# A change to a kernel

A Trainium2 kernel in raw Bass. Each change is traced through the code before it is run; then its result is given, and at the end why.

## The inputs

From the reference program:

~~~python
D_MODEL = 1024
BATCH = 1
SEQ = 2048
DEPTH = 2
DEC_BATCH = 8
DEC_SEQ = 8
PAST_LEN = 2048
PAGE_SIZE = 128
HEAD_DIM = 64
D_MIX = D_MODEL
H_SB = 6
H_DSA = 6
H_DSA_KV = 2
D_SB = H_SB * HEAD_DIM
D_DSA = H_DSA * HEAD_DIM
D_CONV = D_MIX - D_SB - D_DSA
D_DSA_KV = H_DSA_KV * HEAD_DIM
CONV_W = 3
N_IDX_HEADS = 8
IDX_DIM = 64
TOPK_MAX = 256
Q_BLOCK = 128
ROPE_THETA = 10000.0
LN_EPS = 1e-5
DN_ALPHA = (2 * DEPTH) ** 0.25
DN_BETA = (8 * DEPTH) ** -0.25
IN_SPLITS = (D_CONV, D_CONV, D_CONV, D_CONV,
             D_SB, D_SB, D_SB, D_SB,
             D_DSA, D_DSA_KV, D_DSA_KV, D_DSA,
             N_IDX_HEADS * IDX_DIM, IDX_DIM, N_IDX_HEADS)
D_IN = sum(IN_SPLITS)
kernel_name = 'hymba_conv_stickbreak_dsa_step'
_drawn_inputs = setup_inputs
def setup_inputs(seed: int = 0) -> dict:
    key = jax.random.key(seed)
    ks = jax.random.split(key, 12)
    n_pages = PAST_LEN // PAGE_SIZE
    n_used = DEC_BATCH * n_pages
    n_pool = n_used + n_used // 4
    f32 = jnp.float32
    x_prompt = jax.random.normal(ks[0], (BATCH, SEQ, D_MODEL), f32)
    x_sample = jax.random.normal(ks[1], (DEC_BATCH, DEC_SEQ, D_MODEL), f32)
    cache_sb_kv = jax.random.normal(ks[2], (DEPTH, n_pool, PAGE_SIZE, 2, H_SB, HEAD_DIM), f32)
    cache_dsa_kv = jax.random.normal(ks[3], (DEPTH, n_pool, PAGE_SIZE, 2, H_DSA_KV, HEAD_DIM), f32)
    cache_dsa_kidx = jax.random.normal(ks[4], (DEPTH, n_pool, PAGE_SIZE, IDX_DIM), f32)
    state_conv = jax.random.normal(ks[5], (DEPTH, DEC_BATCH, CONV_W - 1, D_CONV), f32)
    page_table = jax.random.permutation(ks[6], n_pool)[:n_used].reshape(DEC_BATCH, n_pages).astype(jnp.int32)
    w_in = jax.random.normal(ks[7], (DEPTH, D_MODEL, D_IN), f32) * D_MODEL ** -0.5
    conv_w = jax.random.normal(ks[8], (DEPTH, CONV_W, D_CONV), f32) * CONV_W ** -0.5
    w_out = jax.random.normal(ks[9], (DEPTH, D_MIX, D_MODEL), f32) * (D_MIX ** -0.5 * DN_BETA)
    ln_g = 1.0 + 0.02 * jax.random.normal(ks[10], (DEPTH, D_MODEL), f32)
    ln_b = 0.02 * jax.random.normal(ks[11], (DEPTH, D_MODEL), f32)
    return {'x_prompt': x_prompt, 'x_sample': x_sample,
            'cache_sb_kv': cache_sb_kv, 'cache_dsa_kv': cache_dsa_kv,
            'cache_dsa_kidx': cache_dsa_kidx, 'state_conv': state_conv,
            'page_table': page_table,
            'w_in': w_in, 'conv_w': conv_w, 'w_out': w_out, 'ln_g': ln_g, 'ln_b': ln_b}
def setup_inputs(seed=0):
    import zlib
    import numpy as np
    out = dict(_drawn_inputs(seed))
    spreads = {}
    factors = {'cache_dsa_kv': 3.023, 'cache_dsa_kidx': 3.227}
    for name, (base, spread) in spreads.items():
        noise = np.random.default_rng([zlib.crc32(name.encode()), seed]).standard_normal(out[name].shape)
        drawn = base * np.exp(spread * noise) if base else spread * noise
        out[name] = jnp.asarray(drawn.astype(out[name].dtype))
    for name, factor in factors.items():
        out[name] = (out[name] * factor).astype(out[name].dtype)
    return out
~~~

## The kernel

This version passes the check below. Parts that the changes do not touch are left out, as marked.

~~~python
from contextlib import ExitStack
import concourse.bass as bass
from concourse import mybir
ALU = mybir.AluOpType
ACT = mybir.ActivationFunctionType
F32 = mybir.dt.float32
I32 = mybir.dt.int32
AX_X = mybir.AxisListType.X
ds = bass.ds
P = 128
D = 1024
KC = D // P
DEPTH = 2
SEQ = 2048
NT = SEQ // P
NB, NQ = 8, 8
NS = NB * NQ
ROWS = SEQ + NS
N_POOL = 160
NPG = 16
HD = 64
HSB, HDSA, HKV, HIDX = 6, 6, 2, 8
# ... lines 23 to 27 left out
CB, CC, CH, CG = 0, 256, 512, 768
SQ, SK, SV, SG = 1024, 1408, 1792, 2176
DQ, DK, DV, DG = 2560, 2944, 3072, 3200
IQ, IK, IW = 3584, 4096, 4160
DIN = 4168
NCH = -(-DIN // 512)
FREE = 512
# ... lines 35 to 40 left out
NKEY = SEQ + NQ
SPG = NPG + 1
SC_OFF = [64 * t * (t + 1) for t in range(NT + 1)]
def build(nc, ins, outs):
    (x_prompt, x_sample, sb_kv, dsa_kv, dsa_kidx, state_conv, page_table, w_in, conv_w, w_out,
     ln_g, ln_b, rope_cs) = ins
    (y_prompt, y_sample, p_sb, p_dsa, p_ki, p_conv, s_sb, s_dsa, s_ki, s_conv) = outs
    XS = nc.dram_tensor("xs", (ROWS, D), F32).ap()
    HS = nc.dram_tensor("hs", (NS, DIN), F32).ap()
    US = nc.dram_tensor("us", (DEPTH, NB, 2 + NQ, 256), F32).ap()
    YS = nc.dram_tensor("ys", (NS, 768), F32).ap()
    QTD = nc.dram_tensor("stick_qT", (384, SEQ), F32).ap()
    KTD = nc.dram_tensor("stick_kT", (384, SEQ), F32).ap()
    SGD = nc.dram_tensor("stick_gateT", (384, SEQ), F32).ap()
    DQD = nc.dram_tensor("sparse_qT", (384, SEQ), F32).ap()
    DKD = nc.dram_tensor("sparse_kT", (P, SEQ), F32).ap()
    DGD = nc.dram_tensor("sparse_gateT", (384, SEQ), F32).ap()
    YTD = nc.dram_tensor("mixT", (D, SEQ), F32).ap()
    SCD = nc.dram_tensor("sample_scores", (NS, NKEY), F32).ap()
    SBD = nc.dram_tensor("sample_bias", (NS, NKEY), F32).ap()
    sb_pool = sb_kv.rearrange("l n p a h d -> l n p (a h d)")
    dsa_pool = dsa_kv.rearrange("l n p a h d -> l n p (a h d)")
    p_sb_r = p_sb.rearrange("l b t a h d -> l (b t) (a h d)")
    p_dsa_r = p_dsa.rearrange("l b t a h d -> l (b t) (a h d)")
    p_ki_r = p_ki.rearrange("l b t d -> l (b t) d")
    s_sb_r = s_sb.rearrange("l b t a h d -> l (b t) (a h d)")
    s_dsa_r = s_dsa.rearrange("l b t a h d -> l (b t) (a h d)")
    s_ki_r = s_ki.rearrange("l b t d -> l (b t) d")
    ctx = ExitStack()
    with ctx:
        def raw_sem(name):
            return ctx.enter_context(nc.semaphore(name))
        credited, credit = [], {}
        def sem(name, ring=1):
            s = raw_sem(name)
            credited.append((s, ring))
            credit[s.name] = ring
            return s
# ... lines 79 to 84 left out
        newbias = ctx.enter_context(nc.sbuf_tensor("newbias", [P, HSB * NQ], F32))
        hsel = ctx.enter_context(nc.sbuf_tensor("hsel", [NS, NQ], F32))
        pages = ctx.enter_context(nc.sbuf_tensor("pages", [1, NB * NPG], I32))
        ARENA = 52500
# ... lines 89 to 96 stand in the diff
                return arena[:, at[0] - n:at[0]]
            return carve
        s_bar, s_near = raw_sem("barrier"), raw_sem("wait_passed")
        def at(s, count):
            return count + credit[s.name]
# ... lines 102 to 107 left out
        s_one, s_init = raw_sem("consts_set"), raw_sem("start_copied")
# ... lines 109 to 113 left out
        def x_rows(l, t):
            if l:
                return XS[t * P:t * P + rows_of(t), :]
            return x_prompt[0, t * P:(t + 1) * P, :] if t < NT else x_sample.rearrange("b t d -> (b t) d")
# ... lines 118 to 142 left out
        SCW, XTC = SC_OFF[NT], ROWS
        W_AT = SCW + NKEY + 1 + 130
# ... lines 145 to 148 left out
        carve = carver()
# ... lines 150 to 152 left out
        xn = [arena[:, SCW + D * v:SCW + D * v + D] for v in range(2)]
        xT = carve(KC * XTC).rearrange("p (c t) -> p c t", c=KC)
        cs = carve(17 * HD).rearrange("p (t d) -> p t d", t=17)
        W1 = carve(KC * 584).rearrange("p (c n) -> p c n", c=KC)
# ... lines 157 to 161 left out
        s_w1, s_cs = sem("w_index_loaded"), sem("rope_table_loaded")
        s_x = sems("x_loaded", 2)
        s_ff, s_fe = sems("transposed_in_psum", 2), sems("transposed_in_sbuf", 2)
# ... lines 165 to 174 left out
        FILLS = [("x", 0)]
# ... lines 176 to 180 left out
        NF = len(FILLS)
        XFILL = [FILLS.index(("x", t)) for t in range(NT + 1)]
# ... lines 183 to 185 left out
        KS_EXTRA = 3
# ... lines 187 to 201 stand in the diff
                    sp.wait_ge(s_rp, at(s_rp, 6 * (l * 17 + d + 1)))
# ... lines 203 to 331 left out
        def index_gpsimd(pool, l):
# ... lines 333 to 354 left out
            for t in range(NT - 3, NT):
# ... lines 356 to 362 stand in the diff
        xqT, xsel = carve(NS), carve(NQ)
        xr = [carve(FREE) for _ in range(2)]
        xs_row = carve(NKEY)
# ... lines 366 to 387 left out
        def sindex_sync(sp, l):
            def load(b, u):
                n = l * NB + b
                if not (isinstance(b, int) and b < 2):
                    sp.wait_ge(s_xqe, at(s_xqe, n - 1))
                    sp.sem_inc(s_near, 1)
                    sp.wait_ge(s_xsel, at(s_xsel, n - 1))
                    sp.sem_inc(s_near, 1)
                r0 = b * NQ
                sample_keys_load(sp, l, b, u, 0)
                sp.dma_start(xk[u][0:NQ, NPG, :], HS[ds(r0, NQ), IK:IK + HD]).then_inc(s_xk[u], 16)
                sp.dma_start(xq[u][0:NS, :], HS[ds(r0, NQ), IQ:IK].rearrange("q (h d) -> h q d", h=HIDX)).then_inc(s_xq[u], 16)
                sp.dma_start(xw[u][0:NS, 0:1], HS[ds(r0, NQ), IW:DIN].rearrange("q h -> h q"),
                             allow_slow_non_contiguous=True).then_inc(s_xq[u], 16)
            def store(b):
                n = l * NB + b
                sp.wait_ge(s_xm, at(s_xm, n + 1))
                sp.sem_inc(s_near, 1)
                sp.dma_start(SCD[ds(b * NQ, NQ), :], xs_row[0:NQ, :]).then_inc(s_xst, 16)
# ... lines 407 to 412 stand in the diff
                load(2 * i + 2, 0)
                store(2 * i + 1)
            load(NB - 1, 1)
            store(NB - 2)
# ... lines 417 to 498 left out
        carve = carver()
        sc, scs, sel_state = scores_region(carve)
        carve(KC * XTC)
        cs = carve(17 * HD).rearrange("p (t d) -> p t d", t=17)
        W2 = [carve(KC * FREE).rearrange("p (c n) -> p c n", c=KC) for _ in range(2)]
        NHB = 4
# ... lines 505 to 514 left out
        CHUNKS = ("sk", "c0", "c1", "dq", "dkv", "sv", "sq", "sg", "dg")
        WD = {"sk": 384, "c0": 512, "c1": 512, "dq": 384, "dkv": 256, "sv": 384, "sq": 384, "sg": 384, "dg": 384}
        COL = {"sk": SK, "dq": DQ, "dkv": DK, "sv": SV, "sq": SQ, "sg": SG, "dg": DG}
        PERM = ("dq", "dg")
        PUNITS = []
# ... lines 520 to 525 left out
        NPU = len(PUNITS)
        UFIRST = {name: [u[0] for u in PUNITS].index(name) for name in CHUNKS}
        NTB = {"sk": 3, "dq": 3, "dkv": 1}
        TRU = [i for i, (name, kind, t, _) in enumerate(PUNITS) if name in NTB and t < NT]
        NTR = len(TRU)
# ... lines 531 to 546 left out
        PSTEPS, PSTORED = [0], [[0] * NHB]
# ... lines 548 to 554 left out
        s_w2 = sems("w_chunk_loaded", 2)
        s_cw, s_pcv = sem("conv_weights_loaded"), sem("conv_state_stored")
        s_pm, s_pe, s_pp = sem("h_in_psum"), sem("h_in_sbuf", 4), sem("h_pool_steps")
        s_hs = sems("h_stored", NHB)
        s_tp, s_te2, s_ts = sem("rows_transposed"), sem("rowsT_in_sbuf", 2), sems("rowsT_stored", 2)
# ... lines 560 to 562 left out
        NBIT = 31
        NSTAT = 1 + 4 * NSEL
        TLAG = 2
        def rows_of(t):
# ... lines 567 to 591 stand in the diff
            def store(i):
                name, kind, t, j = PUNITS[i]
                h, st = hb[i % NHB], s_hs[i % NHB]
                if kind == "F" and name in ("c0", "c1"):
# ... lines 596 to 633 left out
                elif t == NT:
                    sp.dma_start(HS[:, COL[name]:COL[name] + 384], h[0:NS, 0:384]).then_inc(st, 16)
            for i in range(NPU + TLAG):
                if i < NPU:
# ... lines 638 to 645 stand in the diff
                    w = NTB[name] * P
                    dst = {"sk": KTD, "dq": DQD, "dkv": DKD}[name].rearrange("(b p) t -> p b t", p=P)
                    sp.wait_ge(s_te2, at(s_te2, l * NTR + n + 1))
                    sp.dma_start(dst[:, :, t * P:(t + 1) * P], tb[n % 2][:, 0:w].rearrange("p (b t) -> p b t", t=P)).then_inc(s_ts[n % 2], 16)
# ... lines 650 to 764 left out
        NCOUNT = (NBIT + 1) * NSEL
        NSTEP = 3 + 3 * NBIT
        s_rej = sem("rejected_counts")
        def select_vector(dve, l):
# ... lines 769 to 806 left out
            for j, t in enumerate(SELTILES):
# ... lines 808 to 815 left out
                dve.wait_ge(s_sel, at(s_sel, b + 4 + 4 * j))
# ... lines 817 to 835 stand in the diff
        s_bs1, s_bd = sem("stick_scanned", 6), sem("value_steps_ready")
        s_b1 = sem("carry_column_set")
        s_bt, s_bc, s_bv = sem("productsT_in_psum", 3), sem("productsT_in_sbuf", 1), sem("products_applied", 2)
        s_by = sem("stick_y_gated", 2)
# ... lines 840 to 846 left out
        DIAGS = [0]
# ... lines 848 to 878 stand in the diff
        def pair_loaded(l, p, loads):
            return 16 * loads * (l * PUSES[p % 2] + p // 2 + 1)
        def stick_tensor(pe, l):
            L0 = l * NSU
            for n in range(NSU + VL):
# ... lines 884 to 895 left out
                if 0 <= n - TL < NSU:
                    m = n - TL
                    w = chunk_width(m)
# ... lines 899 to 905 stand in the diff
                        for b in range(w // P):
                            k = nc.tensor.transpose(bank[4 + h][:, b * P:(b + 1) * P], stay[m % 3][:, h, FREE - w + b * P:FREE - w + (b + 1) * P], ident[:])
                    k.then_inc(s_bt, 1)
                if 0 <= n - VL:
                    m = n - VL
                    p, t, c = SUNITS[m]
                    w = chunk_width(m)
# ... lines 913 to 919 stand in the diff
                        for h in range(2):
                            a = h * HD
                            k = nc.tensor.matmul(bank[6 + g % 2][a:a + HD, 0:P], bdV[p % 2][:, kt, a:a + HD], stayT[m % 2][:, h, b * P:(b + 1) * P],
                                                 start=(diagonal(m) and b == 0), stop=(c == 0 and b == w // P - 1), skip_group_check=True)
                    k.then_inc(s_bv, 1)
        def stick_scalar(act, l):
            L0 = l * NSU
            for n in range(NSU + TL):
# ... lines 928 to 941 left out
                if 0 <= n - TL:
# ... lines 943 to 946 left out
                    nc.scalar.copy(stayT[m % 2][:, :, 0:w], psum[:, 4 * FREE:6 * FREE].rearrange("p (h k) -> p h k", h=2)[:, :, 0:w]).then_inc(s_bc, 1)
        def stick_gpsimd(pool, l):
            L0 = l * NSU
            for u in range(3):
# ... lines 951 to 973 stand in the diff
        def stick_vector(dve, l):
            L0 = l * NSU
            bias_end(NT)
            dve.wait_ge(s_b1, at(s_b1, 3 * (l + 1)))
            for n in range(NSU + GL):
# ... lines 979 to 995 left out
                if n >= GL and SUNITS[n - GL][2] == 0:
# ... lines 997 to 1000 left out
                    dve.wait_ge(s_bgl[p % 2], at(s_bgl[p % 2], pair_loaded(l, p, 1)))
                    dve.wait_ge(s_blc, at(s_blc, 3 * l + p + 1))
                    dve.wait_ge(s_bys[g // 4 % 2], at(s_bys[g // 4 % 2], 16 * (l * 6 + g // 8)))
                    nc.vector.scalar_tensor_tensor(byo[g // 4 % 2][:, t % 4 * P:(t % 4 + 1) * P], bank[6 + g % 2][:, 0:P], bVlT[p % 2][:, t:t + 1],
# ... lines 1005 to 1014 stand in the diff
        nm = [carve(2) for _ in range(2)]
        rs, ri = ([carve(2) for _ in range(4)] for _ in range(2))
        DJOBS = [(t, c) for t in range(NT) for c in range(3)]
        NDJ = len(DJOBS)
        DUNITS = [(e, k) for e, (t, c) in enumerate(DJOBS) for k in range(t // 4 + 1)]
        NDU = len(DUNITS)
        DFIRST = [DUNITS.index((e, 0)) for e in range(NDJ)] + [NDU]
        s_dk, s_dv = sem("d_keys_loaded"), sem("d_values_loaded")
        s_dq, s_dys = sems("d_queries_loaded", 2), sems("d_y_stored", 2)
        s_dz, s_db = sem("logits_in_psum"), sem("logits_biased", 4)
        s_dm, s_dx, s_de = sem("maximum_ready"), sem("minus_maximum_ready", 2), sem("exp_logits_ready", 8)
        s_dr, s_dn = sem("sum_inverted", 4), sem("p_normalised", 8)
# ... lines 1027 to 1049 stand in the diff
            U0, J0 = l * NDU, l * NDJ
            pe.wait_ge(s_dk, at(s_dk, 16 * (l + 1)))
            for e in range(NDJ + DL):
# ... lines 1053 to 1094 left out
        def sparse_scalar(act, l):
            U0, J0 = l * NDU, l * NDJ
            for e in range(NDJ + DL):
# ... lines 1098 to 1105 left out
                if e < NDJ:
                    w = (DJOBS[e][0] + 1) * P
                    act.wait_ge(s_dx, at(s_dx, J0 + e + 1))
                    for g in range(2):
                        nc.scalar.activation(lg[e % 4][:, g, 0:w], lg[e % 4][:, g, 0:w], ACT.Exp, bias=nm[e % 2][:, g:g + 1],
# ... lines 1111 to 1121 stand in the diff
                if e < NDJ:
                    t, c = DJOBS[e]
                    if e >= 4:
                        dve.wait_ge(s_dt, at(s_dt, U0 + DFIRST[e - 3]))
# ... lines 1126 to 1143 left out
                if e >= DL + 1:
# ... lines 1145 to 1147 left out
                    dve.wait_ge(s_dav, at(s_dav, U0 + DFIRST[f + 1]))
                    dve.wait_ge(s_dq[q % 2], at(s_dq[q % 2], 32 * (2 * l + q // 2 + 1)))
                    dve.wait_ge(s_dys[q % 2], at(s_dys[q % 2], 16 * (2 * l + q // 2)))
                    nc.vector.tensor_tensor(dyo[q % 2][:, c, t % 4 * P:(t % 4 + 1) * P], bank[6 + f % 2][:, 0:P],
# ... lines 1152 to 1169 stand in the diff
        s_akf, s_ake = sems("a_kT_in_psum", 2), sems("a_kT_in_sbuf", 2)
# ... lines 1171 to 1175 left out
        s_amx, s_ap, s_ayb, s_ayc = sem("a_maximum_steps"), sem("a_exp_logits_ready"), sem("a_yb_in_psum"), sem("a_yc_in_psum")
        s_aye, s_ays = sem("a_y_in_sbuf"), sem("a_y_stored")
        s_amx2 = sem("a_sum_inverted")
        def by_two(eng, body):
# ... lines 1180 to 1204 stand in the diff
                sp.sem_inc(s_near, 1)
                for h in range(HSB):
                    rows = slice(h * NQ, (h + 1) * NQ)
# ... lines 1208 to 1216 stand in the diff
                load(2 * i + 2, 0)
# ... lines 1218 to 1234 stand in the diff
                m = l * (NB // 2) + i
                pe.wait_ge(s_aq[u], at(s_aq[u], 16 * NAQ * (m + 1)))
                pe.wait_ge(s_aqe, at(s_aqe, n))
                pe.sem_inc(s_near, 1)
# ... lines 1239 to 1335 left out
        def sattn_vector(dve, l):
            def body(b, u, i):
# ... lines 1338 to 1370 left out
                nc.vector.reciprocal(ari[0:HQ], ars[0:HQ]).then_inc(s_amx2, 1)
                dve.wait_ge(s_ayb, at(s_ayb, n + 1))
                dve.wait_ge(s_ayc, at(s_ayc, n + 1))
                dve.wait_ge(s_ays, at(s_ays, 16 * 12 * n))
# ... lines 1375 to 1390 stand in the diff
        s_otf, s_ote = sems("o_sample_in_psum", 2), sems("o_sample_in_sbuf", 2)
        s_omm, s_ore = sems("o_in_psum", 2), sems("o_residual_added", 2)
        s_oln, s_oact, s_ost = sem("o_norm_steps"), sem("o_rsqrt_steps"), sems("o_stored", 2)
        s_osc = sem("o_conv_state_stored")
# ... lines 1395 to 1421 stand in the diff
            sp.dma_start(og[0:NS, 384:768], HS[:, DG:DG + 384]).then_inc(s_ol, 16)
            sp.dma_start(oy[0:NS, :], YS[:, :]).then_inc(s_ol, 16)
            for k in range(3):
                sp.dma_start(ou[0:NS, k * 256:(k + 1) * 256], US[l, :, k:k + NQ, :]).then_inc(s_ol, 16)
# ... lines 1426 to 1434 stand in the diff
                sp.wait_ge(s_ost[v], at(s_ost[v], 16 * OUSES[v] * (l + 1)))
            sp.wait_ge(s_osc, at(s_osc, 16 * (l + 1)))
# ... lines 1437 to 1646 left out
~~~

## The check

Each version is built for the chip and then run in the instruction-level simulator with its race detector on. The run must end, and the outputs must be finite and agree with the reference within bounds. A version can fail by a data race, a semaphore race, a deadlock, NaN or inf, wrong values, a read of memory that it has not written, or a refusal by the build. The simulator fills memory that was never written with NaN and refuses most reads of bytes that still belong to an earlier tile.

## Change 1, to the kernel above

~~~diff
--- before.py
+++ after.py
@@ -89,8 +89,8 @@
         arena = ctx.enter_context(nc.sbuf_tensor("arena", [P, ARENA], F32))
         psum = ctx.enter_context(nc.psum_tensor("banks", [P, 8 * FREE], F32))
         bank = [psum[:, i * FREE:(i + 1) * FREE] for i in range(8)]
-        def carver():
-            at = [0]
+        def carver(start=0):
+            at = [start]
             def carve(n):
                 at[0] += n
                 assert at[0] <= ARENA, at[0]
@@ -187,15 +187,21 @@
         def stored_rows(l, t):
             r = t % 3
             return 16 * (l * (KSTORES[r] + (KS_EXTRA if r == NT % 3 else 0)) + t // 3)
+        def load_x_tile(sp, l, t):
+            sp.dma_start(xn[t % 2][0:rows_of(t), :], x_rows(l, t)).then_inc(s_x[t % 2], 16)
+        def load_index_weights(sp, l):
+            sp.dma_start(W1, w_in[l].rearrange("(c p) n -> p c n", p=P)[:, :, IQ:DIN]).then_inc(s_w1, 16)
+            sp.dma_start(cs, rope_cs.rearrange("(t p) d -> p t d", p=P)).then_inc(s_cs, 16)
         def index_sync(sp, l):
-            sp.dma_start(cs, rope_cs.rearrange("(t p) d -> p t d", p=P)).then_inc(s_cs, 16)
-            sp.dma_start(W1, w_in[l].rearrange("(c p) n -> p c n", p=P)[:, :, IQ:DIN]).then_inc(s_w1, 16)
-            sp.wait_ge(s_init, 16 * 2)
+            if l == 0:
+                load_x_tile(sp, l, 0)
+                load_index_weights(sp, l)
+                load_x_tile(sp, l, 1)
+                sp.wait_ge(s_init, 16 * 2)
             for t in range(NT + 3):
-                if t <= NT:
-                    if t >= 2:
-                        sp.wait_ge(s_ff[1], at(s_ff[1], l * NF + XFILL[t - 2] + 1))
-                    sp.dma_start(xn[t % 2][0:rows_of(t), :], x_rows(l, t)).then_inc(s_x[t % 2], 16)
+                if 2 <= t <= NT:
+                    sp.wait_ge(s_ff[1], at(s_ff[1], l * NF + XFILL[t - 2] + 1))
+                    load_x_tile(sp, l, t)
                 if t >= 2:
                     d = t - 2
                     r = d % 3
@@ -356,7 +362,7 @@
                 mask(t)
         carve = carver()
         sc, scs, sel_state = scores_region(carve)
-        carve(KC * XTC + 17 * HD)
+        carve(KC * XTC + 17 * HD + KC * FREE)
         xk = [carve(SPG * HD).rearrange("p (j d) -> p j d", j=SPG) for _ in range(2)]
         xkT = carve(SPG * P)
         xq, xw = [carve(HD) for _ in range(2)], [carve(2) for _ in range(2)]
@@ -407,6 +413,7 @@
             sp.wait_ge(s_xm0, at(s_xm0, 2 * (l + 1)))
             sp.sem_inc(s_near, 1)
             load(0, 0)
+            load_chunk(sp, l, 0)
             with sp.Fori(0, NB // 2 - 1) as i:
                 load(2 * i + 1, 1)
                 store(2 * i)
@@ -567,25 +574,24 @@
             return NS if t == NT else P
         def scores(t):
             return scs[0:NS, :] if t == NT else sc[:, SC_OFF[t]:SC_OFF[t + 1]]
+        def load_chunk(sp, l, c):
+            name = CHUNKS[c]
+            if c >= 2:
+                sp.wait_ge(s_pm, at(s_pm, l * NPU + UFIRST[CHUNKS[c - 1]]))
+            src = w_in[l].rearrange("(c p) n -> p c n", p=P)
+            w, s = W2[c % 2], s_w2[c % 2]
+            if name in PERM:
+                for h in range(HDSA):
+                    d = (h % 3) * P + h // 3 * HD
+                    sp.dma_start(w[:, :, d:d + HD], src[:, :, COL[name] + h * HD:COL[name] + (h + 1) * HD]).then_inc(s, 16)
+            elif name in ("c0", "c1"):
+                for j, col in enumerate((CC, CH, CB, CG)):
+                    a = col + P * (name == "c1")
+                    sp.dma_start(w[:, :, j * P:(j + 1) * P], src[:, :, a:a + P]).then_inc(s, 16)
+            else:
+                sp.dma_start(w[:, :, 0:WD[name]], src[:, :, COL[name]:COL[name] + WD[name]]).then_inc(s, 16)
         def project_sync(sp, l):
-            def load_w(c):
-                name = CHUNKS[c]
-                if c >= 2:
-                    sp.wait_ge(s_pm, at(s_pm, l * NPU + UFIRST[CHUNKS[c - 1]]))
-                src = w_in[l].rearrange("(c p) n -> p c n", p=P)
-                w, s = W2[c % 2], s_w2[c % 2]
-                if name in PERM:
-                    for h in range(HDSA):
-                        d = (h % 3) * P + h // 3 * HD
-                        sp.dma_start(w[:, :, d:d + HD], src[:, :, COL[name] + h * HD:COL[name] + (h + 1) * HD]).then_inc(s, 16)
-                elif name in ("c0", "c1"):
-                    for j, col in enumerate((CC, CH, CB, CG)):
-                        a = col + P * (name == "c1")
-                        sp.dma_start(w[:, :, j * P:(j + 1) * P], src[:, :, a:a + P]).then_inc(s, 16)
-                else:
-                    sp.dma_start(w[:, :, 0:WD[name]], src[:, :, COL[name]:COL[name] + WD[name]]).then_inc(s, 16)
-            load_w(0)
-            load_w(1)
+            load_chunk(sp, l, 1)
             for b in range(2):
                 sp.dma_start(cwT[:, b, :], conv_w[l].rearrange("k c -> c k")[b * P:(b + 1) * P, :],
                              allow_slow_non_contiguous=True).then_inc(s_cw, 16)
@@ -638,8 +644,15 @@
                     name = PUNITS[i][0]
                     c = CHUNKS.index(name)
                     if i == UFIRST[name] + 2 and 1 <= c < len(CHUNKS) - 1:
-                        load_w(c + 1)
+                        load_chunk(sp, l, c + 1)
                     store(i)
+                    if i == UFIRST["dg"] + 4:
+                        for k in range(NHB):
+                            sp.wait_ge(s_hs[k], at(s_hs[k], 16 * (l * PSTORED[NPU][k] + PSTORED[UFIRST["sg"]][k])))
+                        for k in range(2):
+                            sp.wait_ge(s_ts[k], at(s_ts[k], 16 * (l + 1) * (NTR // 2)))
+                        sp.wait_ge(s_pm, at(s_pm, l * NPU + UFIRST["dg"]))
+                        load_stick_qk(sp, l, 0)
                 if i - TLAG in TRU:
                     n = TRU.index(i - TLAG)
                     name, kind, t, _ = PUNITS[i - TLAG]
@@ -817,19 +830,24 @@
                 nc.vector.scalar_tensor_tensor(v, v, thr[0:r, t:t + 1], e, ALU.is_ge, ALU.subtract).then_inc(s_sel, 1)
         carve = carver()
         sc, scs, sel_state = scores_region(carve)
-        bQT, bKT, bSG = ([carve(SEQ) for _ in range(2)] for _ in range(3))
-        bV, bdV = ([carve(SEQ).rearrange("p (t c) -> p t c", t=NT) for _ in range(2)] for _ in range(2))
+        sets = [None, [carve(SEQ) for _ in range(5)]]
+        sets[0] = [carve(SEQ) for _ in range(3)]
+        stayT = [carve(1024).rearrange("p (h k) -> p h k", h=2) for _ in range(2)]
+        byo = [carve(FREE) for _ in range(2)]
         bVl = [carve(P)[0:NT, :] for _ in range(2)]
         bVlT = [carve(NT) for _ in range(2)]
+        carve = carver(W_AT + KC * XTC + 17 * HD + KC * FREE)
+        sets[0] += [carve(SEQ) for _ in range(2)]
+        bV, bdV = ([sets[u][k].rearrange("p (t c) -> p t c", t=NT) for u in range(2)] for k in range(2))
+        bSG, bQT, bKT = ([sets[u][k] for u in range(2)] for k in range(2, 5))
         keep, stay = ([carve(2 * 513).rearrange("p (h k) -> p h k", h=2) for _ in range(3)] for _ in range(2))
-        stayT = [carve(1024).rearrange("p (h k) -> p h k", h=2) for _ in range(2)]
-        byo = [carve(FREE) for _ in range(2)]
         NPAIR = HSB // 2
         SUNITS = [(p, t, c) for p in range(NPAIR) for t in range(NT) for c in range(t // 4, -1, -1)]
         NSU = len(SUNITS)
         SPAIR = NSU // NPAIR
         SLAST = {16 * p + t: SUNITS.index((p, t, 0)) for p in range(NPAIR) for t in range(NT)}
         s_bl, s_bvl, s_bgl = sems("stick_qk_loaded", 2), sems("stick_values_loaded", 2), sems("stick_gate_loaded", 2)
+        s_bva = sem("stick_first_values_loaded")
         s_bys, s_bs, s_bias = sems("stick_y_stored", 2), sem("sample_bias_stored"), sem("bias_ready")
         s_blt, s_blc = sem("last_values_in_psum"), sem("last_values_in_sbuf")
         s_bz, s_bk, s_bm = sem("stick_z_in_psum"), sem("keep_ready", 2), sem("keep_masked")
@@ -848,31 +866,51 @@
         for i in range(NSU):
             DIAGS.append(DIAGS[-1] + diagonal(i))
         PUSES = (2, 1)
+        def load_stick_qk(sp, l, p):
+            rows = slice(p * P, (p + 1) * P)
+            sp.dma_start(bKT[p % 2], KTD[rows, :]).then_inc(s_bl[p % 2], 16)
+            sp.dma_start(bQT[p % 2], QTD[rows, :]).then_inc(s_bl[p % 2], 16)
+        def load_stick_values(sp, l, p, t0, t1, s):
+            u = p % 2
+            v = p_sb_r[l, :, 384 + p * P:384 + (p + 1) * P]
+            tiled = v.rearrange("(t p) c -> p t c", p=P)
+            t2 = max(t0, 1)
+            if t0 == 0:
+                sp.dma_start(bVl[u], tiled[P - 1, :, :]).then_inc(s, 16)
+                sp.dma_start(bdV[u][1:P, 0, :], v[0:P - 1, :]).then_inc(s, 16)
+            sp.dma_start(bV[u][:, t0:t1, :], tiled[:, t0:t1, :]).then_inc(s, 16)
+            sp.dma_start(bdV[u][:, t2:t1, :], v[t2 * P - 1:t1 * P - 1, :].rearrange("(t p) c -> p t c", p=P)).then_inc(s, 16)
+        VLOADS = (2, 4, 4)
+        def values_loaded(l, p):
+            if p == 1:
+                return 16 * VLOADS[1] * (l + 1)
+            return 16 * (l * (VLOADS[0] + VLOADS[2]) + VLOADS[0] + (VLOADS[2] if p == 2 else 0))
         def stick_sync(sp, l):
-            def load(p):
-                u = p % 2
-                if p >= 2:
-                    sp.wait_ge(s_bv, at(s_bv, l * NSU + (p - 1) * SPAIR))
-                    sp.wait_ge(s_by, at(s_by, l * 48 + (p - 1) * NT))
-                rows = slice(p * P, (p + 1) * P)
-                sp.dma_start(bKT[u], KTD[rows, :]).then_inc(s_bl[u], 16)
-                sp.dma_start(bQT[u], QTD[rows, :]).then_inc(s_bl[u], 16)
-                v = p_sb_r[l, :, 384 + p * P:384 + (p + 1) * P].rearrange("(t p) c -> p t c", p=P)
-                sp.dma_start(bVl[u], v[P - 1, :, :]).then_inc(s_bvl[u], 16)
-                sp.dma_start(bV[u], v).then_inc(s_bvl[u], 16)
-                sp.dma_start(bdV[u][1:P, :, :], v[0:P - 1, :, :]).then_inc(s_bvl[u], 16)
-                sp.dma_start(bdV[u][0:1, 1:NT, :], v[P - 1:P, 0:NT - 1, :]).then_inc(s_bvl[u], 16)
-                sp.dma_start(bSG[u], SGD[rows, :]).then_inc(s_bgl[u], 16)
-            load(0)
+            def load_gate(p):
+                sp.dma_start(bSG[p % 2], SGD[p * P:(p + 1) * P, :]).then_inc(s_bgl[p % 2], 16)
+            load_stick_values(sp, l, 0, 0, 4, s_bva)
+            load_stick_values(sp, l, 0, 4, NT, s_bvl[0])
+            load_gate(0)
             sp.wait_ge(s_bias, at(s_bias, l * NSEL + 1))
             sp.dma_start(SBD[:, :], scs[0:NS, :]).then_inc(s_bs, 16)
-            load(1)
+            load_stick_qk(sp, l, 1)
+            load_stick_values(sp, l, 1, 0, NT, s_bvl[1])
+            load_gate(1)
             for g in range(4 * NPAIR):
                 p, q = g // 4, g % 4
                 sp.wait_ge(s_by, at(s_by, l * 48 + 4 * (g + 1)))
                 sp.dma_start(YTD[256 + p * P:256 + (p + 1) * P, q * FREE:(q + 1) * FREE], byo[g % 2]).then_inc(s_bys[g % 2], 16)
                 if g == 3:
-                    load(2)
+                    sp.wait_ge(s_bv, at(s_bv, l * NSU + SPAIR))
+                    load_stick_qk(sp, l, 2)
+                    load_stick_values(sp, l, 2, 0, NT, s_bvl[0])
+                    load_gate(2)
+                if g == 7:
+                    sp.wait_ge(s_bv, at(s_bv, l * NSU + 2 * SPAIR))
+                    load_sparse_keys(sp, l)
+                    load_sparse_queries(sp, l, 0)
+                    load_sparse_values(sp, l)
+                    load_sparse_queries(sp, l, 1)
             for u in range(2):
                 sp.wait_ge(s_bys[u], at(s_bys[u], 96 * (l + 1)))
             sp.wait_ge(s_bs, at(s_bs, 16 * (l + 1)))
@@ -899,7 +937,10 @@
                     pe.wait_ge(s_bs1, at(s_bs1, 2 * (L0 + m + 1)))
                     pe.wait_ge(s_bc, at(s_bc, L0 + m))
                     if n < NSU and n % SPAIR == 2:
-                        pe.wait_ge(s_bvl[u], at(s_bvl[u], pair_loaded(l, p, 4)))
+                        if p == 0:
+                            pe.wait_ge(s_bva, at(s_bva, 64 * (l + 1)))
+                        else:
+                            pe.wait_ge(s_bvl[u], at(s_bvl[u], values_loaded(l, p)))
                         nc.tensor.transpose(bank[4][:, 0:NT], bVl[u], ident[0:NT, 0:NT]).then_inc(s_blt, 1)
                         pe.wait_ge(s_blc, at(s_blc, 3 * l + n // SPAIR + 1))
                     for h in range(2):
@@ -913,7 +954,7 @@
                     g = 16 * p + t
                     pe.wait_ge(s_bc, at(s_bc, L0 + m + 1))
                     if diagonal(m):
-                        pe.wait_ge(s_bd, at(s_bd, 6 * l + (3, 4, 6)[p]))
+                        pe.wait_ge(s_bd, at(s_bd, 7 * l + (3 if t < 4 else 4, 5, 7)[p]))
                         pe.wait_ge(s_by, at(s_by, l * 48 + g - 1))
                     for b in range(w // P):
                         kt = 4 * c + b
@@ -951,23 +992,28 @@
                 nc.gpsimd.memset(keep[u][:, :, FREE:FREE + 1], 1.0).then_inc(s_b1, 1)
             for u in range(2):
                 nc.gpsimd.memset(bdV[u][0:1, 0, :], 0.0).then_inc(s_bd, 1)
-            def differences(p):
+            def differences(p, t0, t1):
                 u = p % 2
-                pool.wait_ge(s_bvl[u], at(s_bvl[u], pair_loaded(l, p, 4)))
+                if t0 == 0 and p == 0:
+                    pool.wait_ge(s_bva, at(s_bva, 64 * (l + 1)))
+                else:
+                    pool.wait_ge(s_bvl[u], at(s_bvl[u], values_loaded(l, p)))
                 if p == 2:
                     nc.gpsimd.memset(bdV[u][0:1, 0, :], 0.0).then_inc(s_bd, 1)
-                pool.wait_ge(s_bd, at(s_bd, 6 * l + (5 if p == 2 else 2)))
-                nc.gpsimd.tensor_tensor(bdV[u], bdV[u], bV[u], ALU.subtract).then_inc(s_bd, 1)
+                pool.wait_ge(s_bd, at(s_bd, 7 * l + (6 if p == 2 else 2)))
+                nc.gpsimd.tensor_tensor(bdV[u][:, t0:t1, :], bdV[u][:, t0:t1, :], bV[u][:, t0:t1, :], ALU.subtract).then_inc(s_bd, 1)
             for n in range(NSU):
                 if n % SPAIR == SPAIR - 2 and n // SPAIR + 1 < NPAIR:
-                    differences(n // SPAIR + 1)
+                    differences(n // SPAIR + 1, 0, NT)
                 if diagonal(n):
                     v = keep[n % 3][:, :, FREE - P:FREE]
                     pool.wait_ge(s_bk, at(s_bk, L0 + n + 1))
                     nc.gpsimd.affine_select(out=v, in_=v, compare_op=ALU.is_ge, fill=1.0, base=-1,
                                             pattern=[[0, 2], [-1, P]], channel_multiplier=1).then_inc(s_bm, 1)
-                if n == 0:
-                    differences(0)
+                if n == 1:
+                    differences(0, 0, 4)
+                if n == 4:
+                    differences(0, 4, NT)
         def bias_end(t):
             r, v = rows_of(t), scores(t)
             nc.vector.tensor_scalar(v, v, 1.0, -OUT_OF_REACH, ALU.subtract, ALU.mult).then_inc(s_bias, 1)
@@ -1005,10 +1051,14 @@
                                                    bSG[p % 2][:, t * P:(t + 1) * P], ALU.add, ALU.mult).then_inc(s_by, 1)
         carve = carver()
         sc = carve(SC_OFF[NT])
+        carve = carver(W_AT)
         dkT = carve(SEQ)
         dvn = carve(SEQ).rearrange("p (t c) -> p t c", t=NT)
-        dqT, dgT = ([carve(3 * FREE).rearrange("p (c q) -> p c q", c=3) for _ in range(2)] for _ in range(2))
-        dyo = [carve(3 * FREE).rearrange("p (c q) -> p c q", c=3) for _ in range(2)]
+        dgT, dqT, dyo = [None] * 2, [None] * 2, [None] * 2
+        for v in (1, 0):
+            dqT[v], dgT[v] = (carve(3 * FREE).rearrange("p (c q) -> p c q", c=3) for _ in range(2))
+        for v in range(2):
+            dyo[v] = carve(3 * FREE).rearrange("p (c q) -> p c q", c=3)
         lg = [carve(2 * SEQ).rearrange("p (g k) -> p g k", g=2) for _ in range(4)]
         pT = [carve(1024).rearrange("p (g k) -> p g k", g=2) for _ in range(2)]
         mx = [carve(8).rearrange("p (g k) -> p g k", g=2) for _ in range(2)]
@@ -1027,23 +1077,28 @@
         s_dt, s_dc, s_dav = sem("p_transposed", 4), sem("pT_ready", 1), sem("pT_applied", 2)
         s_dy = sem("sparse_y_gated", 2)
         DL = 3
+        def load_sparse_keys(sp, l):
+            sp.dma_start(dkT, DKD[:, :]).then_inc(s_dk, 16)
+        def load_sparse_values(sp, l):
+            sp.dma_start(dvn, p_dsa_r[l, :, P:2 * P].rearrange("(t p) c -> p t c", p=P)).then_inc(s_dv, 16)
+        def load_sparse_queries(sp, l, q):
+            toks = slice(q * FREE, (q + 1) * FREE)
+            sp.dma_start(dqT[q % 2], DQD.rearrange("(c p) t -> p c t", p=P)[:, :, toks]).then_inc(s_dq[q % 2], 16)
+            sp.dma_start(dgT[q % 2], DGD.rearrange("(c p) t -> p c t", p=P)[:, :, toks]).then_inc(s_dq[q % 2], 16)
         def sparse_sync(sp, l):
-            def load(q):
-                if q >= 2:
-                    sp.wait_ge(s_dy, at(s_dy, l * NDJ + 12 * (q - 1)))
-                    sp.wait_ge(s_dz, at(s_dz, l * NDU + DFIRST[12 * (q - 1)]))
-                toks = slice(q * FREE, (q + 1) * FREE)
-                sp.dma_start(dqT[q % 2], DQD.rearrange("(c p) t -> p c t", p=P)[:, :, toks]).then_inc(s_dq[q % 2], 16)
-                sp.dma_start(dgT[q % 2], DGD.rearrange("(c p) t -> p c t", p=P)[:, :, toks]).then_inc(s_dq[q % 2], 16)
-            sp.dma_start(dkT, DKD[:, :]).then_inc(s_dk, 16)
-            load(0)
-            sp.dma_start(dvn, p_dsa_r[l, :, P:2 * P].rearrange("(t p) c -> p t c", p=P)).then_inc(s_dv, 16)
-            load(1)
             for q in range(4):
                 sp.wait_ge(s_dy, at(s_dy, l * NDJ + 12 * (q + 1)))
                 sp.dma_start(YTD[640:1024, q * FREE:(q + 1) * FREE].rearrange("(c p) t -> p c t", p=P), dyo[q % 2]).then_inc(s_dys[q % 2], 16)
                 if q + 2 < 4:
-                    load(q + 2)
+                    sp.wait_ge(s_dz, at(s_dz, l * NDU + DFIRST[12 * (q + 1)]))
+                    load_sparse_queries(sp, l, q + 2)
+                if q == 2:
+                    sp.wait_ge(s_dz, at(s_dz, l * NDU + DFIRST[36]))
+                    sp.wait_ge(s_db, at(s_db, 2 * (l * NDU + DFIRST[42])))
+                    sp.wait_ge(s_dys[0], at(s_dys[0], 32 * (l + 1)))
+                    load_pages(sp, l, 0, 0)
+                    sp.wait_ge(s_az0, at(s_az0, 4 * l + 2))
+                    load_rows(sp, l, 0, 0)
             for u in range(2):
                 sp.wait_ge(s_dys[u], at(s_dys[u], 32 * (l + 1)))
         def sparse_tensor(pe, l):
@@ -1111,11 +1166,17 @@
                                              accum_out=rs[e % 4][:, g:g + 1]).then_inc(s_de, 1)
         def sparse_gpsimd(pool, l):
             J0 = l * NDJ
+            nc.gpsimd.memset(aq[0], 0.0).then_inc(s_az0, 1)
+            nc.gpsimd.memset(aq2[0], 0.0).then_inc(s_az0, 1)
             for e in range(NDJ):
                 w = (DJOBS[e][0] + 1) * P
                 pool.wait_ge(s_dr, at(s_dr, J0 + e + 1))
                 for g in range(2):
                     nc.gpsimd.tensor_scalar(lg[e % 4][:, g, 0:w], lg[e % 4][:, g, 0:w], ri[e % 4][:, g:g + 1], None, ALU.mult).then_inc(s_dn, 1)
+            pool.wait_ge(s_dys[0], at(s_dys[0], 32 * (l + 1)))
+            pool.wait_ge(s_db, at(s_db, 2 * (l + 1) * NDU))
+            nc.gpsimd.memset(akv[0][:, NPG, :], 0.0).then_inc(s_az0, 1)
+            nc.gpsimd.memset(adk[0][:, NPG, :], 0.0).then_inc(s_az0, 1)
         def sparse_vector(dve, l):
             U0, J0 = l * NDU, l * NDJ
             for e in range(NDJ + DL + 1):
@@ -1152,18 +1213,26 @@
                                             dgT[q % 2][:, c, t % 4 * P:(t % 4 + 1) * P], ALU.mult).then_inc(s_dy, 1)
         carve = carver()
         HQ = HSB * NQ
-        akv = [carve(SPG * 768).rearrange("p (j c) -> p j c", j=SPG) for _ in range(2)]
-        adk = [carve(SPG * 256).rearrange("p (j c) -> p j c", j=SPG) for _ in range(2)]
-        aq, aq2 = [carve(P) for _ in range(2)], [carve(P) for _ in range(2)]
-        abias = [carve(NKEY) for _ in range(2)]
-        aqT = carve(2 * HQ)
+        A_DK = W_AT + 2 * SEQ + 6 * FREE
+        akv0, adk1 = carve(SPG * 768), carve(SPG * 256)
+        carve = carver(SCW)
+        abias0 = carve(NKEY)
+        carve = carver(W_AT)
+        alg, adkT, abias1 = carve(SPG * P), carve(SPG * P), carve(NKEY)
+        aqT, ayb, ayc = carve(2 * HQ), carve(384), carve(P)
+        amx, anm, ars, ari = carve(8), carve(1), carve(1), carve(1)
+        carve = carver(A_DK)
+        adk0, akv1 = carve(SPG * 256), carve(SPG * 768)
+        ael, asp, asum, aw, apT = (carve(SPG * HQ) for _ in range(5))
         aKT = [carve(384) for _ in range(2)]
-        adkT, alg = carve(SPG * P), carve(SPG * P)
-        ael, asp, asum, aw, apT = (carve(SPG * HQ) for _ in range(5))
-        ayb, ayc = carve(384), carve(P)
-        amx, anm, ars, ari = carve(8), carve(1), carve(1), carve(1)
+        aq_1, aq2_1 = carve(P), carve(P)
+        carve = carver(ARENA - 2 * P)
+        aq_0, aq2_0 = carve(P), carve(P)
+        akv = [a.rearrange("p (j c) -> p j c", j=SPG) for a in (akv0, akv1)]
+        adk = [a.rearrange("p (j c) -> p j c", j=SPG) for a in (adk0, adk1)]
+        aq, aq2, abias = (aq_0, aq_1), (aq2_0, aq2_1), (abias0, abias1)
         ZC = [(0, 10), (10, SPG)]
-        s_az = sem("a_zeroed")
+        s_az0, s_az = sem("a_first_row_zeroed"), sem("a_zeroed")
         s_akv, s_aq = sems("a_pages_loaded", 2), sems("a_rows_loaded", 2)
         NKV, NAQ = 2 * SPG, 18
         s_aqf, s_aqe = sem("a_qT_in_psum"), sem("a_qT_in_sbuf")
@@ -1180,25 +1249,29 @@
             with eng.Fori(0, NB // 2) as i:
                 for u in range(2):
                     body(2 * i + u, u, i)
+        def load_pages(sp, l, b, u):
+            for j in range(NPG):
+                pg = sp.value_load(pages[0:1, ds(b * NPG + j, 1)], min_val=0, max_val=N_POOL - 1)
+                sp.dma_start(akv[u][:, j, :], sb_pool[l, ds(pg, 1), :, :].rearrange("o p c -> (o p) c")).then_inc(s_akv[u], 16)
+                sp.dma_start(adk[u][:, j, :], dsa_pool[l, ds(pg, 1), :, :].rearrange("o p c -> (o p) c")).then_inc(s_akv[u], 16)
+        def load_new_rows(sp, l, b, u):
+            sp.dma_start(akv[u][0:NQ, NPG, :], s_sb_r[l, ds(b * NQ, NQ), :]).then_inc(s_akv[u], 16)
+            sp.dma_start(adk[u][0:NQ, NPG, :], s_dsa_r[l, ds(b * NQ, NQ), :]).then_inc(s_akv[u], 16)
+        def load_rows(sp, l, b, u):
+            for h in range(HSB):
+                rows = slice(h * NQ, (h + 1) * NQ)
+                a, g = h % 2 * HD, h // 3 * HD
+                sp.dma_start(aq[u][rows, a:a + HD], HS[ds(b * NQ, NQ), SQ + h * HD:SQ + (h + 1) * HD]).then_inc(s_aq[u], 16)
+                sp.dma_start(aq2[u][rows, g:g + HD], HS[ds(b * NQ, NQ), DQ + h * HD:DQ + (h + 1) * HD]).then_inc(s_aq[u], 16)
+                sp.dma_start(abias[u][rows, :], SBD[ds(b * NQ, NQ), :]).then_inc(s_aq[u], 16)
         def sattn_sync(sp, l):
             def load(b, u):
                 n = l * NB + b
-                if not (isinstance(b, int) and b == 0):
-                    sp.wait_ge(s_ayc, at(s_ayc, n - 1))
-                    sp.sem_inc(s_near, 1)
-                r0 = b * NQ
-                for j in range(NPG):
-                    pg = sp.value_load(pages[0:1, ds(b * NPG + j, 1)], min_val=0, max_val=N_POOL - 1)
-                    sp.dma_start(akv[u][:, j, :], sb_pool[l, ds(pg, 1), :, :].rearrange("o p c -> (o p) c")).then_inc(s_akv[u], 16)
-                    sp.dma_start(adk[u][:, j, :], dsa_pool[l, ds(pg, 1), :, :].rearrange("o p c -> (o p) c")).then_inc(s_akv[u], 16)
-                sp.dma_start(akv[u][0:NQ, NPG, :], s_sb_r[l, ds(r0, NQ), :]).then_inc(s_akv[u], 16)
-                sp.dma_start(adk[u][0:NQ, NPG, :], s_dsa_r[l, ds(r0, NQ), :]).then_inc(s_akv[u], 16)
-                for h in range(HSB):
-                    rows = slice(h * NQ, (h + 1) * NQ)
-                    a, g = h % 2 * HD, h // 3 * HD
-                    sp.dma_start(aq[u][rows, a:a + HD], HS[ds(r0, NQ), SQ + h * HD:SQ + (h + 1) * HD]).then_inc(s_aq[u], 16)
-                    sp.dma_start(aq2[u][rows, g:g + HD], HS[ds(r0, NQ), DQ + h * HD:DQ + (h + 1) * HD]).then_inc(s_aq[u], 16)
-                    sp.dma_start(abias[u][rows, :], SBD[ds(b * NQ, NQ), :]).then_inc(s_aq[u], 16)
+                sp.wait_ge(s_ayc, at(s_ayc, n - 1))
+                sp.sem_inc(s_near, 1)
+                load_pages(sp, l, b, u)
+                load_new_rows(sp, l, b, u)
+                load_rows(sp, l, b, u)
             def store(b):
                 n = l * NB + b
                 sp.wait_ge(s_aye, at(s_aye, 2 * (n + 1)))
@@ -1208,9 +1281,11 @@
                     g = h // 3 * HD
                     sp.dma_start(YS[ds(b * NQ, NQ), h * HD:(h + 1) * HD], ayb[rows, h * HD:(h + 1) * HD]).then_inc(s_ays, 16)
                     sp.dma_start(YS[ds(b * NQ, NQ), 384 + h * HD:384 + (h + 1) * HD], ayc[rows, g:g + HD]).then_inc(s_ays, 16)
-            sp.wait_ge(s_az, at(s_az, 10 * (l + 1)))
+            sp.wait_ge(s_az0, at(s_az0, 4 * (l + 1)))
             sp.sem_inc(s_near, 1)
-            load(0, 0)
+            load_new_rows(sp, l, 0, 0)
+            sp.wait_ge(s_az, at(s_az, 6 * (l + 1)))
+            sp.sem_inc(s_near, 1)
             with sp.Fori(0, NB // 2 - 1) as i:
                 load(2 * i + 1, 1)
                 store(2 * i)
@@ -1218,17 +1293,19 @@
                 store(2 * i + 1)
             load(NB - 1, 1)
             store(NB - 2)
+            sp.wait_ge(s_ayc, at(s_ayc, l * NB + NB - 1))
+            sp.sem_inc(s_near, 1)
+            load_output_first(sp, l)
             store(NB - 1)
             sp.wait_ge(s_ays, at(s_ays, 16 * 12 * NB * (l + 1)))
             sp.sem_inc(s_near, 1)
         def sattn_gpsimd(pool, l):
-            for u in range(2):
-                nc.gpsimd.memset(akv[u][:, NPG, :], 0.0).then_inc(s_az, 1)
-                nc.gpsimd.memset(adk[u][:, NPG, :], 0.0).then_inc(s_az, 1)
-                nc.gpsimd.memset(aq[u], 0.0).then_inc(s_az, 1)
-                nc.gpsimd.memset(aq2[u], 0.0).then_inc(s_az, 1)
             nc.gpsimd.memset(asum[:, NPG * HQ:], 0.0).then_inc(s_az, 1)
             nc.gpsimd.memset(alg, 0.0).then_inc(s_az, 1)
+            nc.gpsimd.memset(akv[1][:, NPG, :], 0.0).then_inc(s_az, 1)
+            nc.gpsimd.memset(adk[1][:, NPG, :], 0.0).then_inc(s_az, 1)
+            nc.gpsimd.memset(aq[1], 0.0).then_inc(s_az, 1)
+            nc.gpsimd.memset(aq2[1], 0.0).then_inc(s_az, 1)
         def sattn_tensor(pe, l):
             def body(b, u, i):
                 n = l * NB + b
@@ -1375,16 +1452,23 @@
                 nc.vector.tensor_copy(ayb[0:HQ, :], bank[3][0:HQ, 0:384]).then_inc(s_aye, 1)
                 dve.wait_ge(s_amx2, at(s_amx2, n + 1))
                 nc.vector.tensor_scalar(ayc[0:HQ, :], bank[3][0:HQ, 384:512], ari[0:HQ], None, ALU.mult).then_inc(s_aye, 1)
+            dve.wait_ge(s_az, at(s_az, 6 * (l + 1)))
+            dve.sem_inc(s_near, 1)
             by_two(dve, body)
         carve = carver()
         wo = carve(KC * D).rearrange("p (c n) -> p c n", c=KC)
-        lng, lnb = carve(D), carve(D)
+        lng, lnb, om0, om1 = (carve(D) for _ in range(4))
+        carve = carver(SPG * 768)
+        orr, oo = ([carve(D) for _ in range(2)] for _ in range(2))
+        carve = carver(W_AT)
         cw = carve(768)
         obg, og, oy, ou = carve(256), carve(768), carve(768), carve(768)
         mix, ocv = carve(D), carve(768)
-        ox, orr, oo = ([carve(D) for _ in range(2)] for _ in range(3))
-        omT = [carve(D).rearrange("p (c t) -> p c t", c=KC) for _ in range(3)]
         ost, omv, ove, ors, otm = carve(12), carve(2), carve(1), carve(1), carve(1)
+        carve = carver(A_DK)
+        om2 = carve(D)
+        ox = [carve(D) for _ in range(2)]
+        omT = [a.rearrange("p (c t) -> p c t", c=KC) for a in (om0, om1, om2)]
         s_ow, s_ol = sems("o_weights_loaded", 2), sem("o_sample_rows_loaded")
         s_ox, s_om = sems("o_residual_loaded", 2), sems("o_mixT_loaded", 3)
         s_omix = sem("o_sample_gated")
@@ -1395,27 +1479,23 @@
         NLN = 11
         OUSES = (9, 8)
         MUSES = [6, 5, 5]
-        def output_sync(sp, l):
-            def load_mix(t):
-                if t >= 3:
-                    sp.wait_ge(s_omm[1], at(s_omm[1], l * 17 + t - 2))
-                sp.dma_start(omT[t % 3], YTD.rearrange("(c p) t -> p c t", p=P)[:, :, t * P:(t + 1) * P]).then_inc(s_om[t % 3], 16)
-            def load_x(t):
-                if t >= 2:
-                    sp.wait_ge(s_ore[1], at(s_ore[1], l * 17 + t - 1))
-                sp.dma_start(ox[t % 2][0:rows_of(t), :], x_rows(l, t)).then_inc(s_ox[t % 2], 16)
+        def load_mix(sp, l, t):
+            sp.dma_start(omT[t % 3], YTD.rearrange("(c p) t -> p c t", p=P)[:, :, t * P:(t + 1) * P]).then_inc(s_om[t % 3], 16)
+        def load_residual(sp, l, t):
+            sp.dma_start(ox[t % 2][0:rows_of(t), :], x_rows(l, t)).then_inc(s_ox[t % 2], 16)
+        def load_output_first(sp, l):
             src = w_out[l].rearrange("(c p) n -> p c n", p=P)
-            load_mix(0)
+            load_mix(sp, l, 0)
             sp.dma_start(wo[:, 0:5, :], src[:, 0:5, :]).then_inc(s_ow[0], 16)
             for g in range(2):
                 sp.dma_start(wo[g * HD:(g + 1) * HD, 5:8, :],
                              w_out[l, 640 + 192 * g:832 + 192 * g, :].rearrange("(c d) n -> d c n", d=HD)).then_inc(s_ow[0], 16)
-            load_mix(1)
-            load_mix(2)
-            load_x(0)
-            load_x(1)
+            for t in range(2):
+                load_mix(sp, l, t + 1)
+                load_residual(sp, l, t)
             sp.dma_start(lng, ln_g[l:l + 1, :].partition_broadcast(P)).then_inc(s_ow[1], 16)
             sp.dma_start(lnb, ln_b[l:l + 1, :].partition_broadcast(P)).then_inc(s_ow[1], 16)
+        def output_sync(sp, l):
             sp.dma_start(cw, conv_w[l:l + 1].rearrange("o k c -> o (k c)").partition_broadcast(P)).then_inc(s_ol, 16)
             sp.dma_start(obg[0:NS, :], HS[:, CB:CB + 256]).then_inc(s_ol, 16)
             sp.dma_start(og[0:NS, 0:384], HS[:, SG:SG + 384]).then_inc(s_ol, 16)
@@ -1426,9 +1506,17 @@
             sp.dma_start(s_conv[l], US[l, :, NQ:NQ + 2, :]).then_inc(s_osc, 16)
             for t in range(NT + 1):
                 if t + 3 < NT:
-                    load_mix(t + 3)
+                    sp.wait_ge(s_omm[1], at(s_omm[1], l * 17 + t + 1))
+                    load_mix(sp, l, t + 3)
                 if t + 2 <= NT:
-                    load_x(t + 2)
+                    sp.wait_ge(s_ore[1], at(s_ore[1], l * 17 + t + 1))
+                    load_residual(sp, l, t + 2)
+                if l + 1 < DEPTH and t == 4:
+                    load_index_weights(sp, l + 1)
+                if l + 1 < DEPTH and t == 6:
+                    for v in range(2):
+                        sp.wait_ge(s_ost[v], at(s_ost[v], 16 * (l * OUSES[v] + 1)))
+                        load_x_tile(sp, l + 1, v)
                 sp.wait_ge(s_oln, at(s_oln, NLN * (l * 17 + t + 1)))
                 sp.dma_start(y_rows(l, t), oo[t % 2][0:rows_of(t), :]).then_inc(s_ost[t % 2], 16)
             for v in range(2):
~~~

### Trace

1. Hunks in order.
- `carver(start=0)` takes a start offset.
- Index: `load_x_tile` and `load_index_weights` are split out and run only at l == 0; `s_x`, `s_w1`, `s_cs`.
- Sample index: `xk` moves up by 4096 columns and chunk 0 goes into `W2[0]`.
- Project: `load_chunk` is hoisted; `load_stick_qk(sp, l, 0)` is issued at dg+4.
- Stick: new arena map, `s_bva`, split values and differences, 7 counts of `s_bd`, and sparse loads at g == 7.
- Sparse: new map, pages and rows of batch 0 loaded early, `s_az0`.
- Sample attention: new map, `s_az` reduced to 6, output loads before the last store.
- Output: new map, and the next layer's index loads at t == 4 and t == 6.

2. Base numbers. SCW = 64·16·17 = 17408 and W_AT = 17408+2056+131 = 19595. xT spans 19595..36491, `cs` 36491..37579, `W1` 37579..42251. `W2[0]` is 37579..41675 and `W2[1]` 41675..45771. A_DK = 19595+4096+3072 = 26763.

3. Sample index. `xk` now starts at 41675, just past `W2[0]`. `load_chunk(sp, l, 0)` takes no wait for c = 0 and overwrites the old `W1`. The old `xk` began at the same column 37579 and was written at the same place in the program, after `s_xm0`. So the question is whether the phase change orders `W1` reads before it; those lines are left out. Printed carves end near 49311, below 52500.

4. `load_stick_qk` for pair 0 inside project. `bQT[0]` and `bKT[0]` are the two carves from 41675, exactly `W2[1]`. Chunks on slot 1 are c0, dq, sv, sg; dg (index 8) is on slot 0. `s_pm >= l * NPU + UFIRST["dg"]` covers the last sg matmul. The source `KTD` comes from row transposes: NTR = 48, 24 per `s_ts`, all issued before dg+4; the wait asks for 16·24(l+1), all of them. `QTD` is asked for by the `s_hs` prefix up to sg.

5. Could that `s_hs` count be reached by later stores? Stores of sg and dg share the four semaphores. Slot reuse of `hb[i % NHB]` needs the earlier store's completion before refill (those waits are left out), and several units lie between. With that, the sq stores are complete before the dg+4 store is issued.

6. Stick map. `sets[1]` is 19595..29835; `sets[0]` V, bdV, SG span 29835..35979; stayT to 38027, byo to 39051, bVl and bVlT to 39339. Keep and stay run 45771..51927. Nothing overlaps the early `bQT[0]`/`bKT[0]`.

7. Stick values. `load_stick_values(…, 0, 4, s_bva)` issues four DMAs, which is 64 and matches `64 * (l + 1)`. The second part issues two on `s_bvl[0]`, pair 2 four: thresholds 16(6l+2) and 16(6l+6). Pair 1 gives 64(l+1). Shifted rows: t = 1..3 take v[127:511], 384 rows; t = 4..15 take v[511:2047], 1536 rows; tile 0 takes v[0:127] on partitions 1..127 with row 0 memset. The same shifted values result.

8. `s_bd`. Two memsets, then 3 after tiles 0..3, 4 after 4..15, 5 pair 1, 6 memset, 7 pair 2. PE waits (3 or 4, 5, 7) agree. The pool's own reads wait for 2 or 6.

9. Does moving differences to n == 1 and n == 4 close a cycle? Pool at n = 1 needs keep of units 0 and 1, thus z of unit 1. The transposes trail by TL and the bVl transpose sits at n = 2 under m = n-TL, so TL is at most 2; VL is hidden, but value products come after that stage. At n = 4 (t = 4, the first four-tile boundary) the pool needs z of unit 4, issued well before the value product of that unit. No cycle shows. PE reads of bdV tiles 0..3 are disjoint from the second difference.

10. g == 7. dkT, dvn, dqT[1], dgT[1], dqT[0], dgT[0] fill 19595..29835, precisely `sets[1]`. `s_by` 32 covers the gates of pair 1; `s_bv` 2·SPAIR covers the products, their differences and z. Pair 2 uses `sets[0]`. Disjoint.

11. Sparse map: dyo[0] 29835..31371, dyo[1] to 32907, lg to 49291, pT to 51339, small tiles to about 51375. `aq_0` starts at 52244, clear of it.

12. Early pages at q == 2. Page columns of `akv0` are 0..12288; SC_OFF[14] = 13440, and `s_db` at 2·DFIRST[42] means tiles up to 13 are biased. `adk0` 26763..31115 covers dqT[0], dgT[0] and part of dyo[0]. `s_dz` at DFIRST[36] closes queries, `s_dy` 36 the gate, `s_dys[0]` 32(l+1) both stores. q = 3 lives in slot 1, already loaded at q == 1, so the `s_db` wait cannot stall. `s_az0` 4l+2 comes from the two memsets that open `sparse_gpsimd`. `abias0` is 17408..19464, the old sample scores, whose `SBD` store stick waited for.

13. The closing pool memsets write 12288..13056 and 30859..31115 after `s_dys[0]` and all `s_db`. New rows wait `s_az0` 4(l+1). Counts: 32+2 = 34 = NKV, 18 = NAQ.

14. Sample attention: alg through ari end at 26622, below 26763; akv1 is 31115..44171, the rest ends at 49275. `s_az` has six increments, matched by sp and DVE. Batch 0 may now start before asum and alg are zeroed. DVE waits for 6; who else writes them lies in left-out lines, though a consumer fed by DVE inherits the wait.

15. `load_output_first` after `s_ayc` = 7 in layer 0: batch 6 finished with slot 0. wo, lng, lnb, om0, om1 end at 12288 inside akv0; om2 and ox, 26763..29835, lie inside adk0. Batch 7 uses akv1 and adk1 (13056..17408); orr and oo (13056..17152) are not loaded early. `YTD` stores were waited for in project, stick and sparse.

16. Next-layer loads. `W1`, `cs` and xn 17408..19456 avoid oo (to 17152), the 19595..24732 group and ox. `XS` rows of tiles 0 and 1 wait for the first store on each `s_ost`; the store of tile 2 needs oo[0] free, so that count is not ambiguous provided the hidden oo wait holds. Layer 1 index no longer loads them again, so counts of 9 and 8 on `s_x` stay.

17. New names used before definition sit in function bodies run later; `cs` is rebound to the same columns. Residual and mix waits keep t+1 in both forms.

18. Forecast. No printed line yields a fault. The riskiest new access is the page load into live score and query columns during sparse, closed by `s_db` at 2·DFIRST[42] together with `s_dys[0]`. Residual doubt sits in the left-out ACT and PE readers of asum and alg. A pass is the likelier end.

Verdict before the run: it passes the check (chance of passing: 82 in 100).

### Result

The version passed the check. It also gave the right result on a Trainium2 chip.

## Why change 1 passed

A near version failed with a data race:

~~~text
RaceCondition: Single-core race (core 0)
READ(arena) without proper synchronization with prior op WRITE(arena) which is Pool instruction #607, but this READ is only synchronized with Pool instructions through #606.
Prior Instruction I-44908 :  PL Memset out=[dt.float32@arena_set+46571:[[52500, 128], [1, 48]]] mode=Const constant=0  update:S[a_zeroed]++1
Current Instruction I-37638 : DVE TensorTensor wait:S[a_sum_steps]>=R[DVE_tmp_37635] out=[dt.float32@arena_set+46523:[[52500, 128], [1, 48]]] in=[dt.float32@arena_set+46571:[[52500, 128], [1, 48]], dt.float32@arena_set+45755:[[52500, 128], [1, 48]]] op=AluOpType.add  update:S[a_sum_steps]++1
~~~

From that version to this one:

~~~diff
--- before.py
+++ after.py
@@ -1056,8 +1056,8 @@
         dvn = carve(SEQ).rearrange("p (t c) -> p t c", t=NT)
         dgT, dqT, dyo = [None] * 2, [None] * 2, [None] * 2
-        for u in (1, 0):
-            dqT[u], dgT[u] = (carve(3 * FREE).rearrange("p (c q) -> p c q", c=3) for _ in range(2))
-        for u in range(2):
-            dyo[u] = carve(3 * FREE).rearrange("p (c q) -> p c q", c=3)
+        for v in (1, 0):
+            dqT[v], dgT[v] = (carve(3 * FREE).rearrange("p (c q) -> p c q", c=3) for _ in range(2))
+        for v in range(2):
+            dyo[v] = carve(3 * FREE).rearrange("p (c q) -> p c q", c=3)
         lg = [carve(2 * SEQ).rearrange("p (g k) -> p g k", g=2) for _ in range(4)]
         pT = [carve(1024).rearrange("p (g k) -> p g k", g=2) for _ in range(2)]
@@ -1453,4 +1453,6 @@
                 dve.wait_ge(s_amx2, at(s_amx2, n + 1))
                 nc.vector.tensor_scalar(ayc[0:HQ, :], bank[3][0:HQ, 384:512], ari[0:HQ], None, ALU.mult).then_inc(s_aye, 1)
+            dve.wait_ge(s_az, at(s_az, 6 * (l + 1)))
+            dve.sem_inc(s_near, 1)
             by_two(dve, body)
         carve = carver()
~~~

The likeliest place to break is the zeroed tail of `asum`. Formerly `sattn_sync` waited for `s_az` at 10 before `load(0, 0)`, so all work on batch 0 followed every memset. Now its pages and rows load during the sparse phase, and its new rows wait only for `s_az0`; the `s_az` wait comes after them. Batch 0's data therefore no longer carries the order.

The added `dve.wait_ge(s_az, at(s_az, 6 * (l + 1)))` before `by_two(dve, body)` restores it for DVE.

The near version lacked that wait. From the printed map `asum` starts at 45803, and its last block at 45803 + 768 = 46571 is the address of the memset and of the DVE read. The message puts the memset at Pool #607 and the DVE's knowledge at #606, likely `memset(adk[0][:, NPG, :], 0.0)`, the last one before `sattn_gpsimd`. The `u` to `v` renaming moves no address.

The deciding rule comes from the message and the code: a read of bytes written on another engine needs a wait that covers that write. The architecture page of the Trainium skill agrees that engines meet only through semaphores. The near version on a chip: not run.

The trace in hindsight. One description is false as written, without bearing on the outcome: step 1 says that `load_x_tile` and `load_index_weights` run only at l == 0, but in `index_sync` only the weight loads and the loads of tiles 0 and 1 stand under `if l == 0`, while `load_x_tile(sp, l, t)` for t from 2 to NT runs in every layer, and `output_sync` calls both for l + 1. Step 14 decided the case: it saw that "Batch 0 may now start before asum and alg are zeroed" and quoted the DVE wait for 6 that closes it. Step 18 nevertheless named the early page load as the riskiest access; its bounds recount correctly (12288 below 13440).

The simulator pass settles for the checker the doubts left in steps 3, 5, 14 and 16 over `W1` readers, reuse of `hb`, other readers of `asum` and `alg`, and reuse of `oo`. Steps 3, 4, 5, 9, 14 and 16 rest partly on left-out lines; step 4's 48 transposes and their place before dg+4 rest on the unprinted filling of `PUNITS`.

To carry over. When a first load is hoisted above a wait for zeroing memsets, list every buffer that wait covered and check that each engine or load reading or writing one still has a wait that covers its memset.
